# A change to a kernel

A Trainium2 kernel in Tile. Each change is traced through the code before it is run; then its result is given, and at the end why.

## The inputs

From the reference program:

~~~python
D_MODEL = 1024
BATCH = 1
SEQ = 256
DEPTH = 1
D_MIX = D_MODEL
ATTN_HEADS = 8
HEAD_DIM = 64
D_ATTN = ATTN_HEADS * HEAD_DIM
CONV_GROUPS = 8
D_CONV = D_MIX - D_ATTN
CONV_WIDTH = 3
IDX_HEADS = 8
IDX_DIM = 64
MAX_TOPK = 256
Q_BLOCK = 128
PEER_HEADS = 8
PEER_KEYS = 128
PEER_EXPERTS = PEER_KEYS * PEER_KEYS
PEER_HALF = 128
PEER_QDIM = 2 * PEER_HALF
PEER_TOPK = 16
EPS = 1e-6
SPLITS = [D_ATTN, D_ATTN, D_ATTN, D_CONV, D_CONV, D_CONV, IDX_HEADS * IDX_DIM, IDX_DIM, IDX_HEADS]
D_IN = sum(SPLITS)
kernel_name = "hybrid_dsa_shortconv_peer_block"
_drawn_inputs = setup_inputs
def setup_inputs(seed: int = 0) -> dict:
    key = jax.random.key(seed)
    ks = jax.random.split(key, 20)
    f32 = jnp.float32
    nrm = lambda k, shape, s: jax.random.normal(k, shape, f32) * s
    return {
        "x": nrm(ks[0], (BATCH, SEQ, D_MODEL), 1.0),
        "c": nrm(ks[1], (BATCH, D_MODEL), 1.0),
        "norm1_w": 1.0 + nrm(ks[2], (D_MODEL,), 0.02),
        "norm2_w": 1.0 + nrm(ks[3], (D_MODEL,), 0.02),
        "w_ada": nrm(ks[4], (D_MODEL, 6 * D_MODEL), D_MODEL ** -0.5),
        "b_ada": nrm(ks[5], (6 * D_MODEL,), 0.02),
        "w_in": nrm(ks[6], (D_MODEL, D_IN), D_MODEL ** -0.5),
        "q_norm_w": 1.0 + nrm(ks[7], (HEAD_DIM,), 0.02),
        "k_norm_w": 1.0 + nrm(ks[8], (HEAD_DIM,), 0.02),
        "conv_w": nrm(ks[9], (CONV_WIDTH, D_CONV), CONV_WIDTH ** -0.5),
        "conv_b": nrm(ks[10], (D_CONV,), 0.01),
        "attn_out_norm_w": 1.0 + nrm(ks[11], (D_ATTN,), 0.02),
        "conv_out_norm_w": 1.0 + nrm(ks[12], (D_CONV,), 0.02),
        "w_out": nrm(ks[13], (D_MIX, D_MODEL), D_MIX ** -0.5),
        "peer_wq": nrm(ks[14], (D_MODEL, PEER_HEADS * PEER_QDIM), D_MODEL ** -0.5),
        "peer_subkeys": nrm(ks[15], (PEER_HEADS, 2, PEER_KEYS, PEER_HALF), PEER_HALF ** -0.5),
        "peer_u": nrm(ks[16], (PEER_EXPERTS, D_MODEL), D_MODEL ** -0.5),
        "peer_v": nrm(ks[17], (PEER_EXPERTS, D_MODEL), PEER_HEADS ** -0.5),
    }
def setup_inputs(seed=0):
    import zlib
    import numpy as np
    out = dict(_drawn_inputs(seed))
    spreads = {}
    factors = {'norm2_w': 10.736,
     'q_norm_w': 8.0,
     'k_norm_w': 8.0,
     'conv_b': 8.0,
     'attn_out_norm_w': 12.183,
     'conv_out_norm_w': 13.36}
    for name, (base, spread) in spreads.items():
        noise = np.random.default_rng([zlib.crc32(name.encode()), seed]).standard_normal(out[name].shape)
        drawn = base * np.exp(spread * noise) if base else spread * noise
        out[name] = __import__('jax').numpy.asarray(drawn.astype(out[name].dtype))
    for name, factor in factors.items():
        out[name] = (out[name] * factor).astype(out[name].dtype)
    return out
~~~

## The kernel

This version passes the check below. Parts that the changes do not touch are left out, as marked.

~~~python
from contextlib import ExitStack
import numpy as np
import concourse.bass as bass
import concourse.tile as tile
from concourse import mybir
F32 = mybir.dt.float32
F32R = mybir.dt.float32r
I32 = mybir.dt.int32
U32 = mybir.dt.uint32
AF = mybir.ActivationFunctionType
OP = mybir.AluOpType
AX = mybir.AxisListType
PSUM = bass.MemoryType.PSUM
D = 1024
L = 256
KD = D // 128
NT = L // 128
H = 8
HD = 64
EPS = 1e-6
NEG = -3.4028234663852886e38
HID = -1.0e30
IDX_TOPK = 64
IDX_SCALE = (64 ** -0.5) * (8 ** -0.5)
ATT_SCALE = HD ** -0.5
NJ = 128
PAIRS = [16 // (a + 1) for a in range(16)]
NC2 = sum(PAIRS)
GT = 4
AHEAD = 2
BUDGET = 1.4
J0 = 64
ADA_AFTER = {n: 1 for n in (1, 2, 3, 4, 6, 8, 10, 12, 14, 17, 18, 20, 21, 22, 24, 25, 26, 28,
                            29, 30, 31, 32, 33, 34)}
def layout(a):
# ... lines 36 to 42 left out
    cols = [b_ada[1], b_ada[0], a["norm1_w"], b_ada[4], b_ada[3], a["norm2_w"]]
# ... lines 44 to 47 left out
    iw = w[:, :, 3648:3656]
    def stat(z):
        n = z.shape[2] // 128
        return z.reshape(KD, 128, n, 128).transpose(2, 1, 0, 3)
# ... lines 52 to 58 left out
    o["qk_w"] = np.stack([np.tile(a["q_norm_w"], 2), np.tile(a["k_norm_w"], 2)], axis=1)
# ... lines 60 to 67 left out
def flat(ap):
    return ap.rearrange("p a b -> p (a b)")
def body(tc, i, out, dbg=None):
    nc = tc.nc
    ctx = ExitStack()
    def pool(name, bufs=1, **kw):
        return ctx.enter_context(tc.tile_pool(name=name, bufs=bufs, **kw))
    def dump(name, ap):
        if dbg is not None and name in dbg:
            nc.sync.dma_start(out=dbg[name], in_=ap)
# ... lines 78 to 82 left out
    p_mm = pool("p_mm", 2, space=PSUM)
    p_g = pool("p_g", 2, space=PSUM)
    raw_pools = [raws]
    turn = [0]
    def load(src):
        turn[0] += 1
        raw = raw_pools[turn[0] % len(raw_pools)].tile([128, D], F32, name="raw")
        nc.sync.dma_start(out=raw, in_=src)
        return raw
    def split(hi, lo, src):
        nc.scalar.copy(hi, src)
        nc.vector.tensor_tensor(lo, src, hi.bitcast(F32), op=OP.subtract)
    def mm3(ps, a, b, first, last):
        nc.tensor.matmul(ps, a[0], b[0], start=first, stop=False)
        nc.tensor.matmul(ps, a[0], b[1], start=False, stop=False)
        nc.tensor.matmul(ps, a[1], b[0], start=False, stop=last)
# ... lines 99 to 101 left out
    def pump(depth):
        while queue and len(loaded) < depth:
            src, use = queue.pop(0)
            loaded.append((load(src), use))
    def advance():
        pump(1)
        raw, use = loaded.pop(0)
        if use is not None:
            use(raw)
            return
        hi = his.tile([128, D], F32R, name="hi")
        lo = los.tile([128, D], F32R, name="lo")
        split(hi, lo, raw)
        ahead.append((hi, lo))
    def fill(n=AHEAD, depth=1):
        while (queue or loaded) and len(ahead) < n:
            pump(depth)
            advance()
        pump(depth)
    def take():
        fill(1)
        return ahead.pop(0)
    ct = keep.tile([128, KD], F32, name="ct")
    nc.sync.dma_start(out=ct, in_=i["ct"])
    ones = keep.tile([128, 128], F32, name="ones")
    nc.vector.memset(ones, 1.0)
    iota = keep.tile([128, 128], F32, name="iota")
    nc.gpsimd.iota(iota, pattern=[[1, 128]], base=0, channel_multiplier=0,
                   allow_small_or_imprecise_dtypes=True)
    ident = keep.tile([128, 128], F32, name="ident")
    nc.gpsimd.affine_select(out=ident, in_=ones, pattern=[[-1, 128]], compare_op=OP.is_equal,
                            fill=0.0, base=0, channel_multiplier=1)
    eps = keep.tile([128, 1], F32, name="eps")
    nc.vector.memset(eps, EPS)
    sc = keep.tile([128, KD], F32, name="sc")
    xs = keep.tile([128, NT, D], F32, name="xs")
    gate2 = keep.tile([128, D], F32, name="gate2")
    h2h = keep.tile([128, KD, L], F32R, name="h2h")
    h2l = keep.tile([128, KD, L], F32R, name="h2l")
    p1 = ExitStack()
    p1.enter_context(tc.manual_schedule())
    def pool1(name, bufs=1, **kw):
        return p1.enter_context(tc.tile_pool(name=name, bufs=bufs, **kw))
# ... lines 145 to 148 left out
    raw_pools.append(raws1)
    def rstd(dst, ssq, n):
        nc.scalar.activation(out=dst, in_=ssq, func=AF.Sqrt, scale=1.0 / n, bias=eps)
        nc.vector.reciprocal(dst, dst)
    first = [(m, k) for m in (1, 0) for k in range(KD)]
    held = {}
    def ada_load():
        if first:
            mk = first.pop(0)
            held[mk] = load(i["w_ada"][mk])
    ada_load()
    nc.scalar.activation(out=sc, in_=ct, func=AF.Silu)
    for tb in range(NT):
        nc.sync.dma_start(out=xs[:, tb], in_=i["x"][tb * 128:(tb + 1) * 128])
    for _ in range(4):
        ada_load()
    cols = a1.tile([128, 6, KD], F32, name="cols")
    nc.gpsimd.dma_start(out=cols, in_=i["cols"])
    gate1 = a1.tile([128, D], F32, name="gate1")
    nc.gpsimd.memset(gate1, 0.0)
    nc.gpsimd.dma_start(out=gate1[0:1], in_=i["b_gate"][0:1])
    nc.gpsimd.memset(gate2, 0.0)
    nc.gpsimd.dma_start(out=gate2[0:1], in_=i["b_gate"][1:2])
    qkw2 = a1.tile([128, 2], F32, name="qkw2")
    nc.gpsimd.dma_start(out=qkw2, in_=i["qk_w"])
    cw = a1.tile([128, 4, 5], F32, name="cw")
    nc.gpsimd.dma_start(out=cw, in_=i["conv"])
    aow = a1.tile([128, 512], F32, name="aow")
    nc.gpsimd.dma_start(out=aow, in_=i["aow"].broadcast_to([128, 512]))
    def ada_row(acc, k):
        def use(raw):
            nc.vector.scalar_tensor_tensor(acc, raw, sc[:, k:k + 1], acc, op0=OP.mult, op1=OP.add)
        return use
    def fold(col, acc, each=None):
        ps = p_g.tile([128, KD], F32, name="pg")
        for n in range(KD):
            nc.tensor.matmul(ps[:, n:n + 1], acc[:, n * 128:n * 128 + 128], ones[:, 0:1], start=True, stop=True)
        return lambda: nc.vector.tensor_tensor(col, ps, col, op=OP.add)
    def first_row(acc, k):
        def use(raw):
            nc.vector.tensor_scalar(acc, raw, sc[:, k:k + 1], None, op0=OP.mult)
        return use
    acc = [w1.tile([128, D], F32, name=f"acc{m}") for m in range(2)]
    def ada_use(acc, k):
        return (ada_row if k else first_row)(acc, k)
    def ada_scale(m):
        nc.vector.scalar_tensor_tensor(cols[:, m], cols[:, m], 1.0, cols[:, m + 2], op0=OP.add, op1=OP.mult)
    hb = [w1.tile([128, D], F32, name=f"hb{tb}") for tb in range(NT)]
    xr = a1.tile([128, NT], F32, name="xr")
    ss2 = a1.tile([128, NT, 2], F32, name="ss2")
    h1 = [a1.tile([128, KD, L], F32R, name=n) for n in ("h1h", "h1l")]
    e0 = ExitStack()
    hT = e0.enter_context(tc.tile_pool(name="a0", bufs=1)).tile([128, KD, L], F32, name="hT")
    def normed(tb):
        nc.vector.tensor_tensor(xr[:, tb:tb + 1], ss2[:, tb, 0:1], ss2[:, tb, 1:2], op=OP.add)
        rstd(xr[:, tb:tb + 1], xr[:, tb:tb + 1], D)
        for g in range(2):
            s = slice(g * 512, (g + 1) * 512)
            nc.vector.tensor_scalar(hb[tb][:, s], xs[:, tb, s], xr[:, tb:tb + 1], None, op0=OP.mult)
    def sumsq(tb, g):
        s = slice(g * 512, (g + 1) * 512)
        nc.scalar.activation(out=hb[tb][:, s], in_=xs[:, tb, s], func=AF.Square, accum_out=ss2[:, tb, g:g + 1])
    def transposed(tb, use=None):
        for g in range(2):
            pt = p_mm.tile([128, 4, 128], F32, name="mm")
            for k in range(4):
                c = (g * 4 + k) * 128
                nc.tensor.transpose(pt[:, k], hb[tb][:, c:c + 128], ident)
            if use is None:
                nc.scalar.copy(hT[:, g * 4:g * 4 + 4, tb * 128:tb * 128 + 128], pt)
            else:
                use(tb, g, pt)
    folds = []
    for n, (m, k) in enumerate([(m, k) for m in (1, 0) for k in range(KD)]):
        ada_use(acc[m], k)(held.pop((m, k)))
        ada_load()
        if k == KD - 1:
            folds.append(fold(cols[:, 1 - m], acc[m]))
        if n == 2:
            for tb in range(NT):
# ... lines 229 to 234 left out
    W = [(i["w_ik"][0].rearrange("p k c -> p (k c)"), None)]
    W += [(i["w_iq"][n].rearrange("p k c -> p (k c)"), None) for n in range(4)]
    W += [(i["w_kv"][0, u, kh].rearrange("p k c -> p (k c)"), None) for u in range(2) for kh in range(2)]
    W += [(i["w_q"][n].rearrange("p k c -> p (k c)"), None) for n in range(4)]
    W += [(i["w_kv"][1, u, kh].rearrange("p k c -> p (k c)"), None) for u in range(2) for kh in range(2)]
    W += [(i["w_c"][n, z].rearrange("p k c -> p (k c)"), None) for n in range(4) for z in range(3)]
    W += [(i["w_out"][n], None) for n in range(KD)]
    W += [(i["wq"][hp].rearrange("p k c -> p (k c)"), None) for hp in range(16)]
    W += [(i["pu"][j].rearrange("p k c -> p (k c)"), None) for j in range(NJ)]
    ada = [(i["w_ada"][2, k], ada_row(gate1, k)) for k in range(KD)]
    ada += [(i["w_ada"][m, k], ada_use(acc[m - 3], k)) for m in (4, 3) for k in range(KD)]
    for n, w in enumerate(W):
        queue.append(w)
        for _ in range(ADA_AFTER.get(n, 0)):
            queue.append(ada.pop(0))
    assert not ada
    for j in range(NJ):
        if j >= 16 and j % 8 == 0 and j < 80:
            k = (j - 16) // 8
            queue.append((i["w_ada"][5, k], ada_row(gate2, k)))
        queue.append((i["pv"][j], None))
    fill(2, 6)
    for f in folds:
        f()
    ada_scale(0)
    for k in range(KD):
        v = hT[:, k]
        if k % 2 == 0:
            nc.vector.tensor_scalar(v, v, cols[:, 0, k:k + 1], cols[:, 1, k:k + 1], op0=OP.mult, op1=OP.add)
        else:
            nc.scalar.activation(out=v, in_=v, func=AF.Identity, scale=cols[:, 0, k:k + 1],
                                 bias=cols[:, 1, k:k + 1])
        split(h1[0][:, k], h1[1][:, k], v)
    dump("h1h", h1[0].bitcast(F32))
    e0.close()
    wa = pool1("wa", 2)
    a2 = pool1("a2")
    iqT = a1.tile([128, 4, L], F32, name="iqT")
    ikT = a1.tile([128, L], F32, name="ikT")
    iwT = a1.tile([128, L], F32, name="iwT")
    iwt = a1.tile([128, NT, 8], F32, name="iwt")
    kn = a1.tile([128, NT, 512], F32, name="kn")
    vt = a1.tile([128, NT, 512], F32, name="vt")
    kT = a1.tile([128, 4, L], F32, name="kT")
    qT = a1.tile([128, 4, L], F32, name="qT")
    ssk = a1.tile([128, NT, H], F32, name="ssk")
    rk = a1.tile([128, NT, H], F32, name="rk")
    rq = a1.tile([128, NT, H], F32, name="rq")
    qkw = a1.tile([128, 1], F32, name="qkw")
    nc.vector.tensor_scalar(qkw, qkw2[:, 0:1], qkw2[:, 1:2], ATT_SCALE, op0=OP.mult, op1=OP.mult)
    blk = a1.tile([128, 2], F32, name="blk")
    nc.vector.memset(blk, 0.0)
    nc.vector.memset(blk[0:64, 0:1], 1.0)
    nc.vector.memset(blk[64:128, 1:2], 1.0)
    ymh = a1.tile([128, KD, L], F32R, name="ymh")
    yml = a1.tile([128, KD, L], F32R, name="yml")
    yc = a1.tile([128, 4, L], F32, name="yc")
    rc = a1.tile([128, L], F32, name="rc")
    SS = [128 * (tb + 1) for tb in range(NT)]
    TS = [slice(tb * 128, tb * 128 + 128) for tb in range(NT)]
    isc = [a1.tile([128, SS[tb]], F32, name=f"isc{tb}") for tb in range(NT)]
    mb = [a1.tile([128, SS[tb]], F32, name=f"mb{tb}") for tb in range(NT)]
    state = {}
    def four(k):
        pp = (p_g, p_mm)[(k // 2) % 2]
        return pp, ("pg", "mm")[(k // 2) % 2]
    def indexer():
        ps = p_mm.tile([128, NT, 8], F32, name="mm")
        for tb in range(NT):
            nc.tensor.matmul(ps[:, tb], iwT[64:72, TS[tb]], ident[64:72, 64:72], start=True, stop=True)
        nc.vector.tensor_scalar(iwt, ps, IDX_SCALE, None, op0=OP.mult)
        yield
        prev = []
        for hp in range(5):
            cur = []
            if hp < 4:
                n = 0
                for h in (2 * hp, 2 * hp + 1):
                    for tb in range(NT):
                        p = slice((h % 2) * 64, (h % 2) * 64 + 64)
                        pp, tag = four(n)
                        n += 1
                        sp = pp.tile([128, SS[tb]], F32, name=tag)
                        nc.tensor.matmul(sp, iqT[p, hp, TS[tb]], ikT[p, :SS[tb]], start=True, stop=True)
                        cur.append((h, tb, sp))
            nxt = []
            for h, tb, sp in cur:
                rl = wk.tile([128, SS[tb]], F32, name=f"rl{tb}")
                nc.scalar.activation(out=rl, in_=sp, func=AF.Relu)
                nxt.append((h, tb, rl))
            for h, tb, rl in prev:
                if h == 0:
                    nc.vector.tensor_scalar(isc[tb], rl, iwt[:, tb, h:h + 1], None, op0=OP.mult)
                else:
                    nc.vector.scalar_tensor_tensor(isc[tb], rl, iwt[:, tb, h:h + 1], isc[tb],
                                                   op0=OP.mult, op1=OP.add)
            prev = nxt
            yield
        for tb in range(NT):
            nc.gpsimd.affine_select(out=isc[tb], in_=isc[tb], pattern=[[-1, SS[tb]]], compare_op=OP.is_ge,
                                    fill=NEG, base=tb * 128, channel_multiplier=1)
        yield
        mx = [a1.tile([128, 8], F32, name=f"mx{tb}") for tb in range(NT)]
        work = [a1.tile([128, SS[tb]], F32, name=f"work{tb}") for tb in range(NT)]
        cur = isc
        for r in range(IDX_TOPK // 8):
            for tb in range(NT):
                nc.vector.max(out=mx[tb], in_=cur[tb])
            for tb in range(NT):
                nc.vector.match_replace(out=work[tb], in_to_replace=mx[tb], in_values=cur[tb], imm_value=NEG)
            cur = work
            if r % 3:
                yield
        for tb in range(NT):
            nc.vector.tensor_tensor(mb[tb], work[tb], isc[tb], op=OP.is_equal)
        for tb in range(NT):
            nc.vector.tensor_scalar(mb[tb], mb[tb], HID, None, op0=OP.mult)
        state["mask"] = True
        yield
    def norms():
        rstd(rk, ssk, HD)
        rstd(rq, state["pq"], HD)
        for tb in range(NT):
            kv = kn[:, tb].rearrange("p (h d) -> p h d", d=64)
            nc.vector.tensor_tensor(kv, kv, rk[:, tb, :, None].to_broadcast([128, H, HD]), op=OP.mult)
        yield
        for tb in range(NT):
            pt = p_mm.tile([128, 4, 128], F32, name="mm")
            for n in range(4):
                nc.tensor.transpose(pt[:, n], kn[:, tb, n * 128:n * 128 + 128], ident)
            nc.scalar.activation(out=kT[:, :, TS[tb]], in_=pt, func=AF.Copy, scale=qkw)
        yield
    mxs = a1.tile([128, NT, H], F32, name="mxs")
    rs = a1.tile([128, NT, H], F32, name="rs")
    ssa = a1.tile([128, NT], F32, name="ssa")
    ra = a1.tile([128, NT], F32, name="ra")
    nm = a1.tile([128, NT, H], F32, name="nm")
    yas = []
    def attend(tb):
        S, t = SS[tb], TS[tb]
        ml = a2.tile([128, H, S], F32, name=f"ml{tb}")
        for g in range(2):
            for n in range(4):
                h = g * 4 + n
                p = slice((h % 2) * 64, (h % 2) * 64 + 64)
                pp, tag = four(n)
                sp = pp.tile([128, S], F32, name=tag)
                nc.tensor.matmul(sp, qT[p, h // 2, t], kT[p, h // 2, :S], start=True, stop=True)
                nc.vector.tensor_tensor_reduce(out=ml[:, h], in0=sp, in1=mb[tb], scale=1.0, scalar=NEG,
                                               op0=OP.add, op1=OP.max, accum_out=mxs[:, tb, h:h + 1])
            yield
        nc.vector.scalar_tensor_tensor(nm[:, tb], mxs[:, tb], -1.0, rq[:, tb], op0=OP.mult, op1=OP.mult)
        for h in range(H):
            nc.scalar.activation(out=ml[:, h], in_=ml[:, h], func=AF.Exp, scale=rq[:, tb, h:h + 1],
                                 bias=nm[:, tb, h:h + 1], accum_out=rs[:, tb, h:h + 1])
            if h % 2:
                yield
        nc.vector.reciprocal(rs[:, tb], rs[:, tb])
        pts = []
        for g in range(2):
            for sb in range(tb + 1):
                pt = p_mm.tile([128, 4, 128], F32, name="mm")
                for n in range(4):
                    nc.tensor.transpose(pt[:, n], ml[:, g * 4 + n, sb * 128:sb * 128 + 128], ident)
                sT = wa.tile([128, 4, 128], F32, name=f"sT{tb}{sb}")
                nc.scalar.copy(sT, pt)
                pts.append(sT)
            yield
        po = p_g.tile([128, H, HD], F32, name="pg")
        for h in range(H):
            for sb in range(tb + 1):
                nc.tensor.matmul(po[:, h], pts[(h // 4) * (tb + 1) + sb][:, h % 4],
                                 vt[:, sb, h * 64:h * 64 + 64], start=sb == 0, stop=sb == tb)
        ya = wa.tile([128, H, HD], F32, name="ya")
        nc.vector.tensor_tensor(ya, po, rs[:, tb, :, None].to_broadcast([128, H, HD]), op=OP.mult)
        yield
        sq = wk.tile([128, 512], F32, name="sq")
        nc.scalar.activation(out=sq, in_=flat(ya), func=AF.Square, accum_out=ssa[:, tb:tb + 1])
        yas.append(ya)
        yield
    def attend_out():
        rstd(ra, ssa, 512)
        for tb in range(NT):
            nc.vector.scalar_tensor_tensor(flat(yas[tb]), flat(yas[tb]), ra[:, tb:tb + 1], aow,
                                           op0=OP.mult, op1=OP.mult)
        yield
        for tb in range(NT):
            pt = p_mm.tile([128, 4, 128], F32, name="mm")
            for n in range(4):
                nc.tensor.transpose(pt[:, n], flat(yas[tb])[:, n * 128:n * 128 + 128], ident)
            split(ymh[:, 0:4, TS[tb]], yml[:, 0:4, TS[tb]], pt)
        yield
    def ev_copy(dst):
        def f(ps):
            nc.scalar.copy(dst, ps[0])
        return f
    def ev_ik(ps):
        nc.scalar.copy(ikT[0:64], ps[0][0:64])
        nc.scalar.copy(ikT[64:128], ps[0][0:64])
        nc.scalar.copy(iwT[64:72], ps[0][64:72])
    def ev_k(u):
        def f(ps):
            for tb in range(NT):
                dst = kn[:, tb, u * 256:u * 256 + 256]
                nc.scalar.copy(dst, ps[tb])
                sq = wk.tile([128, 4, 64], F32, name="sq")
                nc.scalar.activation(out=flat(sq), in_=dst, func=AF.Square)
                nc.vector.tensor_reduce(out=ssk[:, tb, u * 4:u * 4 + 4], in_=sq, axis=AX.X, op=OP.add)
        return f
    def ev_v(u):
        def f(ps):
            for tb in range(NT):
                nc.scalar.copy(vt[:, tb, u * 256:u * 256 + 256], ps[tb])
        return f
    def ev_q(n):
        def f(ps):
            nc.scalar.copy(qT[:, n], ps[0])
            sq = wk.tile([128, L], F32, name="sq")
            nc.scalar.activation(out=sq, in_=ps[0], func=AF.Square)
            if n == 0:
                state["pq"] = p_acc.tile([128, NT, H], F32, name="acc")
            def stat():
                for tb in range(NT):
                    nc.tensor.matmul(state["pq"][:, tb, 2 * n:2 * n + 2], sq[:, TS[tb]], blk,
                                     start=True, stop=True)
            state["stat"] = stat
        return f
    def ev_cc(n):
        def f(ps):
            state["cc"] = wk.tile([128, L], F32, name="cc")
            nc.scalar.copy(state["cc"], ps[0])
            state["up"] = wk.tile([128, L + 2], F32, name="up")
            nc.gpsimd.memset(state["up"][:, 0:2], 0.0)
        return f
    def ev_cx(n):
        def f(ps):
            up = state["up"]
            nc.vector.tensor_tensor(up[:, 2:], ps[0], state["cc"], op=OP.mult)
            y = yc[:, n]
            nc.vector.tensor_scalar(y, up[:, 0:L], cw[:, n, 0:1], cw[:, n, 3:4], op0=OP.mult, op1=OP.add)
            for j in range(1, 3):
                nc.vector.scalar_tensor_tensor(y, up[:, j:j + L], cw[:, n, j:j + 1], y, op0=OP.mult, op1=OP.add)
        return f
    def ev_cb(n):
        def f(ps):
            y = yc[:, n]
            nc.vector.tensor_tensor(y, ps[0], y, op=OP.mult)
            sq = wk.tile([128, L], F32, name="sq")
            nc.scalar.activation(out=sq, in_=y, func=AF.Square)
            if n == 0:
                state["pss"] = p_acc.tile([128, L], F32, name="acc")
            def stat():
                nc.tensor.matmul(state["pss"], ones, sq, start=n == 0, stop=n == 3)
            state["stat"] = stat
        return f
    def mm_T(ps, w, half):
        for k in range(half * 4, half * 4 + 4):
            s = slice(k * 128, k * 128 + 128)
            mm3(ps[0], (w[0][:, s], w[1][:, s]), (h1[0][:, k], h1[1][:, k]), k == 0, k == KD - 1)
    def mm_kv(kh):
        def f(ps, w, half):
            for k4 in range(half * 2, half * 2 + 2):
                k = kh * 4 + k4
                s = slice(k4 * 256, k4 * 256 + 256)
                for tb in range(NT):
                    mm3(ps[tb], (h1[0][:, k, TS[tb]], h1[1][:, k, TS[tb]]), (w[0][:, s], w[1][:, s]),
                        k == 0, k == KD - 1)
        return f
    jobs = [(mm_T, 1, ev_ik)]
    jobs += [(mm_T, 1, ev_copy(iqT[:, n])) for n in range(4)]
    for u in range(2):
        jobs += [(mm_kv(0), 2, None), (mm_kv(1), 0, ev_k(u))]
    jobs += [(mm_T, 1, ev_q(n)) for n in range(4)]
    for u in range(2):
        jobs += [(mm_kv(0), 2, None), (mm_kv(1), 0, ev_v(u))]
    for n in range(4):
        jobs += [(mm_T, 1, ev_cc(n)), (mm_T, 1, ev_cx(n)), (mm_T, 1, ev_cb(n))]
    side = []
    starts = {5: indexer(), 14: norms()}
    pend = None
    ps = None
    mid = None
    late = []
    for n, (mm, banks, ev) in enumerate(jobs):
        if n in starts:
            side.append(starts[n])
        if state.pop("mask", False):
            late += [attend(0), attend(1)]
        w = take()
        fill(AHEAD, 6)
        if banks:
            ps = [p_acc.tile([128, 256], F32, name="acc") for _ in range(banks)]
        mm(ps, w, 0)
        stat = state.pop("stat", None)
        if stat is not None:
            stat()
        if late and next(late[0], 0) == 0:
            late.pop(0)
        mm(ps, w, 1)
        if pend is not None:
            pend()
        pend = (lambda ev=ev, ps=ps: ev(ps)) if ev is not None else None
        if len(late) > 1 and next(late[1], 0) == 0:
            late.pop(1)
        for z in list(side):
            if next(z, 0) == 0:
                side.remove(z)
    pend()
    def row_done(acc):
        for n in range(2):
            s = slice(n * 512, (n + 1) * 512)
            ps = p_mm.tile([128, 512], F32, name="mm")
            nc.tensor.matmul(ps, ones, acc[:, s], start=True, stop=True)
            nc.scalar.copy(acc[:, s], ps)
    def conv_out():
        rstd(rc, state["pss"], 512)
        for n in range(4):
            y = yc[:, n]
            nc.vector.tensor_tensor(y, y, rc, op=OP.mult)
            nc.scalar.activation(out=ymh[:, 4 + n], in_=y, func=AF.Copy, scale=cw[:, n, 4:5])
            nc.vector.scalar_tensor_tensor(yml[:, 4 + n], y, cw[:, n, 4:5], ymh[:, 4 + n].bitcast(F32),
                                           op0=OP.mult, op1=OP.subtract)
    state.pop("stat")()
    while late:
        for z in list(late):
            if next(z, 0) == 0:
                late.remove(z)
    for _ in attend_out():
        pass
    conv_out()
    row_done(gate1)
    po = [[p_acc.tile([128, 512], F32, name="acc") for _ in range(2)] for _ in range(NT)]
    def out_proj(n, tb, w, ds=(0, 1)):
        k = n
        t = TS[tb]
        for d in ds:
            s = slice(d * 512, d * 512 + 512)
            mm3(po[tb][d], (ymh[:, k, t], yml[:, k, t]), (w[0][:, s], w[1][:, s]), n == 0, n == KD - 1)
    ws = {}
    for n in range(KD):
        ws[n] = take()
        fill(min(AHEAD, KD - 1 - n), 6)
        if n < KD - 2:
            for tb in range(NT):
                out_proj(n, tb, ws[n])
    dump("ymh", ymh.bitcast(F32))
    def after(tb):
        for d in range(2):
            s = slice(d * 512, d * 512 + 512)
            tmp = wa.tile([128, 512], F32, name="tmp", tag="ya")
            nc.vector.tensor_tensor(tmp, po[tb][d], gate1[:, s], op=OP.mult)
            nc.vector.tensor_tensor(xs[:, tb, s], xs[:, tb, s], tmp, op=OP.add)
            sumsq(tb, d)
    for m in (4, 3):
        fold(cols[:, 7 - m], acc[m - 3])()
    ada_scale(3)
    def second(tb, g, pt):
        v = wa.tile([128, 4, 128], F32, name="v", tag="sT00")
        for z in range(4):
            k = g * 4 + z
            if z % 2:
                nc.scalar.activation(out=v[:, z], in_=pt[:, z], func=AF.Identity, scale=cols[:, 3, k:k + 1],
                                     bias=cols[:, 4, k:k + 1])
            else:
                nc.vector.tensor_scalar(v[:, z], pt[:, z], cols[:, 3, k:k + 1], cols[:, 4, k:k + 1],
                                        op0=OP.mult, op1=OP.add)
        s = (slice(None), slice(g * 4, g * 4 + 4), TS[tb])
        split(h2h[s], h2l[s], v)
    for tb in range(NT):
        for d in range(2):
            for n in range(KD - 2, KD):
                out_proj(n, tb, ws[n], (d,))
        after(tb)
        if tb == 0:
            normed(tb)
    transposed(0, second)
    normed(1)
    transposed(1, second)
    dump("x1", xs)
    dump("h2h", h2h.bitcast(F32))
    raw_pools.pop()
    fill(AHEAD)
    p1.close()
    B0 = pool("B0").tile([128, NJ // 2, L], F32, name="B0")
    tr = pool("tr")
    gw = pool("gw", 2)
    Ti = tr.tile([128, L], F32, name="Ti")
    Tj = tr.tile([128, L], F32, name="Tj")
    Tg = tr.tile([128, L], F32, name="Tg")
    p2 = ExitStack()
    r1 = p2.enter_context(tc.tile_pool(name="r1", bufs=1))
    r2 = p2.enter_context(tc.tile_pool(name="r2", bufs=2))
    def retrieve():
        skT = r1.tile([128, 16, 128], F32, name="skT")
        nc.scalar.dma_start(out=skT, in_=i["sk"])
        v16 = [r1.tile([128, 16, 16], F32, name=f"v16{tb}") for tb in range(NT)]
        x16 = [r1.tile([128, 16, 16], U32, name=f"x16{tb}") for tb in range(NT)]
        def top16(items, tag):
# ... lines 633 to 637 left out
            for n, (c, v, x) in enumerate(items):
                w = r2.tile([128, c.shape[-1]], F32, name=f"{tag}{n}")
                nc.vector.match_replace(out=w, in_to_replace=v[:, 0:8], in_values=c, imm_value=NEG)
                ws.append(w)
            for w, (c, v, x) in zip(ws, items):
                nc.vector.max(out=v[:, 8:16], in_=w)
            for w, (c, v, x) in zip(ws, items):
                nc.vector.max_index(out=x[:, 8:16], in_max=v[:, 8:16], in_values=w)
        def stage1(hp, sg):
            top16([(sg[:, tb], v16[tb][:, hp], x16[tb][:, hp]) for tb in range(NT)], "wv")
        def scores(hp, pqT):
            ps = p_acc.tile([128, NT, 128], F32, name="acc")
            for tb in range(NT):
                nc.tensor.matmul(ps[:, tb], pqT[:, tb * 128:tb * 128 + 128], skT[:, hp], start=True, stop=True)
            sg = r2.tile([128, NT, 128], F32, name="sg", bufs=10)
            nc.scalar.copy(sg, ps)
            todo.append((hp, sg))
        todo = []
        prev = None
        for hp in range(16):
            w = take()
            fill()
            ps = p_mm.tile([128, L], F32, name="mm")
            for k in range(KD):
                s = slice(k * 128, k * 128 + 128)
                mm3(ps, (w[0][:, s], w[1][:, s]), (h2h[:, k], h2l[:, k]), k == 0, k == KD - 1)
                if k == 3 and prev is not None:
                    scores(hp - 1, prev)
            prev = r2.tile([128, L], F32, name="pqT")
            nc.scalar.copy(prev, ps)
            if hp > 2 and hp % 3:
                stage1(*todo.pop(0))
        scores(15, prev)
        yield 0
# ... lines 672 to 674 left out
        TB = range(NT)
        vv = [v16[tb].rearrange("p (h z) k -> p h z k", z=2) for tb in TB]
        xf = [r1.tile([128, 16, 16], F32, name=f"xf{tb}") for tb in TB]
        xv = [z.rearrange("p (h z) k -> p h z k", z=2) for z in xf]
        for tb in TB:
            nc.vector.tensor_copy(xf[tb], x16[tb])
        for tb in TB:
            nc.vector.tensor_scalar(xv[tb][:, :, 0], xv[tb][:, :, 0], 128.0, None, op0=OP.mult)
        yield 1.2
        cv = [r1.tile([128, H, NC2], F32, name=f"cv{tb}") for tb in TB]
        ce = [r1.tile([128, H, NC2], F32, name=f"ce{tb}") for tb in TB]
# ... lines 686 to 709 left out
        tv = [r1.tile([128, H, 16], F32, name=f"tv{tb}") for tb in TB]
        tx = [r1.tile([128, H, 16], U32, name=f"tx{tb}") for tb in TB]
# ... lines 712 to 714 left out
        tf = [r1.tile([128, H, 16], F32, name=f"tf{tb}") for tb in TB]
        gg = [r1.tile([128, H, 16], F32, name=f"gg{tb}") for tb in TB]
        gs = [r1.tile([128, H], F32, name=f"gs{tb}") for tb in TB]
        ef = [r1.tile([128, H, 16], F32, name=f"ef{tb}") for tb in TB]
        for tb in TB:
# ... lines 720 to 723 left out
        for tb in TB:
            for h in range(H):
                for k in range(16):
                    ju = r2.tile([128, NC2], F32, name="ju")
# ... lines 728 to 735 left out
            ei = r1.tile([128, 128], I32, name="ei")
            nc.vector.tensor_copy(ei, flat(ef[tb]))
            yield 0.8
            ih = r1.tile([128, 128], I32, name="ih")
            nc.vector.tensor_scalar(ih, ei, 7, None, op0=OP.arith_shift_right)
            nc.vector.tensor_scalar(ei, ei, 127, None, op0=OP.bitwise_and)
            fi = r1.tile([128, 2, 128], F32, name="fi")
            nc.vector.tensor_copy(fi[:, 0], ih)
            nc.vector.tensor_copy(fi[:, 1], ei)
            pt = p_acc.tile([128, 3, 128], F32, name="acc")
# ... lines 746 to 754 left out
    def Bj(j):
        return B0[:, j] if j < NJ // 2 else B1[:, j - NJ // 2]
    def u_tile(j, done):
        w = take()
        fill()
        ps = p_mm.tile([128, L], F32, name="mm")
# ... lines 761 to 766 left out
        if done > 0:
            ge = gw.tile([128, L], F32, name="ge")
            nc.scalar.activation(out=ge[:, :done], in_=ps[:, :done], func=AF.Gelu_apprx_tanh)
            nc.vector.tensor_tensor(b[:, :done], b[:, :done], ge[:, :done], op=OP.mult)
    def g_tile(g, j):
        ps = p_g.tile([128, GT, 128], F32, name="pg")
        oi = gw.tile([128, GT, 128], F32, name="oi")
        oj = gw.tile([128, GT, 128], F32, name="oj")
# ... lines 775 to 781 left out
        hb = NJ // 2
# ... lines 783 to 799 left out
    for _ in gen:
# ... lines 801 to 803 left out
    B1 = pool("B1").tile([128, NJ // 2, L], F32, name="B1")
# ... lines 805 to 811 left out
    po = [[p_acc.tile([128, 512], F32, name="acc") for _ in range(2)] for _ in range(NT)]
    for j in range(NJ):
        v = take()
        fill()
        wh = gw.tile([128, L], F32R, name="wh", tag="oi")
        wl = gw.tile([128, L], F32R, name="wl", tag="oj")
        split(wh, wl, Bj(j))
        for tb in range(NT):
# ... lines 820 to 825 left out
    for tb in range(NT):
        for d in range(2):
            s = slice(d * 512, d * 512 + 512)
            tmp = gw.tile([128, 512], F32, name="oj")
# ... lines 830 to 833 left out
def kernel(**inputs):
# ... lines 835 to 838 left out
    for name, a in layout({n: np.asarray(z) for n, z in inputs.items()}).items():
        arrays[f"in_{name}_dram"] = a
        ins[name] = nc.dram_tensor(f"in_{name}_dram", a.shape, mybir.dt.from_np(a.dtype),
                                   kind="ExternalInput").ap()
    out = nc.dram_tensor("out_0_dram", (L, D), F32, kind="ExternalOutput").ap()
# ... lines 844 to 848 left out
~~~

## The check

Each version is built for the chip and then run in the instruction-level simulator with its race detector on. The run must end, and the outputs must be finite and agree with the reference within bounds. A version can fail by a data race, a semaphore race, a deadlock, NaN or inf, wrong values, a read of memory that it has not written, or a refusal by the build. The simulator fills memory that was never written with NaN and refuses most reads of bytes that still belong to an earlier tile. Tile gives a tile its slot at its first write; tiles of one tag take their slots in the order in which the code first writes them, while other ready work may be reordered; a deadlock over slots is found when the kernel is built. The race detector takes semaphore waits and drains, with what follows from them, as order. Queue order serves between TensorE's matmuls and transposes, except in the row-tile case below; on another engine it does not order a compute instruction's write after an earlier compute instruction's read, whatever the distance. It also counts as data races, when nothing orders them, two engines on one PSUM bank and 32-partition quadrant, reads included; two matmuls from different row tiles of one tiling mode into one bank and quadrant; and two Pool instructions in which different Q7 cores both read or both write the same 16 partitions, the cores being counted from each operand's start partition. A wait on an engine's compute instruction covers its earlier compute instructions. Most reads of SBUF or PSUM bytes last written under another tensor's name are refused, padding included.

## Change 1, to the kernel above

~~~diff
--- before.py
+++ after.py
@@ -208,16 +208,13 @@
     def sumsq(tb, g):
         s = slice(g * 512, (g + 1) * 512)
         nc.scalar.activation(out=hb[tb][:, s], in_=xs[:, tb, s], func=AF.Square, accum_out=ss2[:, tb, g:g + 1])
-    def transposed(tb, use=None):
+    def transposed(tb):
         for g in range(2):
             pt = p_mm.tile([128, 4, 128], F32, name="mm")
             for k in range(4):
                 c = (g * 4 + k) * 128
                 nc.tensor.transpose(pt[:, k], hb[tb][:, c:c + 128], ident)
-            if use is None:
-                nc.scalar.copy(hT[:, g * 4:g * 4 + 4, tb * 128:tb * 128 + 128], pt)
-            else:
-                use(tb, g, pt)
+            nc.scalar.copy(hT[:, g * 4:g * 4 + 4, tb * 128:tb * 128 + 128], pt)
     folds = []
     for n, (m, k) in enumerate([(m, k) for m in (1, 0) for k in range(KD)]):
         ada_use(acc[m], k)(held.pop((m, k)))
@@ -236,9 +233,9 @@
     W += [(i["w_iq"][n].rearrange("p k c -> p (k c)"), None) for n in range(4)]
     W += [(i["w_kv"][0, u, kh].rearrange("p k c -> p (k c)"), None) for u in range(2) for kh in range(2)]
     W += [(i["w_q"][n].rearrange("p k c -> p (k c)"), None) for n in range(4)]
+    W += [(i["w_c"][n, z].rearrange("p k c -> p (k c)"), None) for n in range(4) for z in range(3)]
     W += [(i["w_kv"][1, u, kh].rearrange("p k c -> p (k c)"), None) for u in range(2) for kh in range(2)]
-    W += [(i["w_c"][n, z].rearrange("p k c -> p (k c)"), None) for n in range(4) for z in range(3)]
-    W += [(i["w_out"][n], None) for n in range(KD)]
+    W += [(i["w_out"][(n + 4) % KD], None) for n in range(KD)]
     W += [(i["wq"][hp].rearrange("p k c -> p (k c)"), None) for hp in range(16)]
     W += [(i["pu"][j].rearrange("p k c -> p (k c)"), None) for j in range(NJ)]
     ada = [(i["w_ada"][2, k], ada_row(gate1, k)) for k in range(KD)]
@@ -423,6 +420,21 @@
             for n in range(4):
                 nc.tensor.transpose(pt[:, n], flat(yas[tb])[:, n * 128:n * 128 + 128], ident)
             split(ymh[:, 0:4, TS[tb]], yml[:, 0:4, TS[tb]], pt)
+        yield
+    def conv_out():
+        yield
+        nc.scalar.activation(out=rc, in_=state["pss"], func=AF.Sqrt, scale=1.0 / 512, bias=eps)
+        nc.vector.reciprocal(rc, rc)
+        yield
+        for n in range(4):
+            y = yc[:, n]
+            nc.vector.tensor_tensor(y, y, rc, op=OP.mult)
+            nc.scalar.activation(out=ymh[:, 4 + n], in_=y, func=AF.Copy, scale=cw[:, n, 4:5])
+            if n % 2:
+                yield
+        for n in range(4):
+            nc.vector.scalar_tensor_tensor(yml[:, 4 + n], yc[:, n], cw[:, n, 4:5], ymh[:, 4 + n].bitcast(F32),
+                                           op0=OP.mult, op1=OP.subtract)
         yield
     def ev_copy(dst):
         def f(ps):
@@ -505,21 +517,24 @@
     for u in range(2):
         jobs += [(mm_kv(0), 2, None), (mm_kv(1), 0, ev_k(u))]
     jobs += [(mm_T, 1, ev_q(n)) for n in range(4)]
+    for n in range(4):
+        jobs += [(mm_T, 1, ev_cc(n)), (mm_T, 1, ev_cx(n)), (mm_T, 1, ev_cb(n))]
     for u in range(2):
         jobs += [(mm_kv(0), 2, None), (mm_kv(1), 0, ev_v(u))]
-    for n in range(4):
-        jobs += [(mm_T, 1, ev_cc(n)), (mm_T, 1, ev_cx(n)), (mm_T, 1, ev_cb(n))]
     side = []
-    starts = {5: indexer(), 14: norms()}
+    starts = {5: indexer(), 14: norms(), 25: conv_out()}
     pend = None
     ps = None
     mid = None
-    late = []
+    late = {}
+    def step(tb):
+        if tb in late and next(late[tb], 0) == 0:
+            late.pop(tb)
     for n, (mm, banks, ev) in enumerate(jobs):
         if n in starts:
             side.append(starts[n])
         if state.pop("mask", False):
-            late += [attend(0), attend(1)]
+            late[0], late[1] = attend(0), attend(1)
         w = take()
         fill(AHEAD, 6)
         if banks:
@@ -528,14 +543,12 @@
         stat = state.pop("stat", None)
         if stat is not None:
             stat()
-        if late and next(late[0], 0) == 0:
-            late.pop(0)
+        step(0)
         mm(ps, w, 1)
         if pend is not None:
             pend()
         pend = (lambda ev=ev, ps=ps: ev(ps)) if ev is not None else None
-        if len(late) > 1 and next(late[1], 0) == 0:
-            late.pop(1)
+        step(1)
         for z in list(side):
             if next(z, 0) == 0:
                 side.remove(z)
@@ -546,37 +559,28 @@
             ps = p_mm.tile([128, 512], F32, name="mm")
             nc.tensor.matmul(ps, ones, acc[:, s], start=True, stop=True)
             nc.scalar.copy(acc[:, s], ps)
-    def conv_out():
-        rstd(rc, state["pss"], 512)
-        for n in range(4):
-            y = yc[:, n]
-            nc.vector.tensor_tensor(y, y, rc, op=OP.mult)
-            nc.scalar.activation(out=ymh[:, 4 + n], in_=y, func=AF.Copy, scale=cw[:, n, 4:5])
-            nc.vector.scalar_tensor_tensor(yml[:, 4 + n], y, cw[:, n, 4:5], ymh[:, 4 + n].bitcast(F32),
-                                           op0=OP.mult, op1=OP.subtract)
-    state.pop("stat")()
-    while late:
-        for z in list(late):
-            if next(z, 0) == 0:
-                late.remove(z)
-    for _ in attend_out():
-        pass
-    conv_out()
-    row_done(gate1)
     po = [[p_acc.tile([128, 512], F32, name="acc") for _ in range(2)] for _ in range(NT)]
     def out_proj(n, tb, w, ds=(0, 1)):
-        k = n
+        k = (n + 4) % KD
         t = TS[tb]
         for d in ds:
             s = slice(d * 512, d * 512 + 512)
             mm3(po[tb][d], (ymh[:, k, t], yml[:, k, t]), (w[0][:, s], w[1][:, s]), n == 0, n == KD - 1)
     ws = {}
+    fin = None
     for n in range(KD):
         ws[n] = take()
         fill(min(AHEAD, KD - 1 - n), 6)
         if n < KD - 2:
             for tb in range(NT):
                 out_proj(n, tb, ws[n])
+                step(tb)
+        if n == 0:
+            row_done(gate1)
+        if not late and fin is None:
+            fin = attend_out()
+        if fin is not None:
+            next(fin, None)
     dump("ymh", ymh.bitcast(F32))
     def after(tb):
         for d in range(2):
@@ -588,18 +592,31 @@
     for m in (4, 3):
         fold(cols[:, 7 - m], acc[m - 3])()
     ada_scale(3)
-    def second(tb, g, pt):
-        v = wa.tile([128, 4, 128], F32, name="v", tag="sT00")
-        for z in range(4):
-            k = g * 4 + z
-            if z % 2:
-                nc.scalar.activation(out=v[:, z], in_=pt[:, z], func=AF.Identity, scale=cols[:, 3, k:k + 1],
-                                     bias=cols[:, 4, k:k + 1])
-            else:
-                nc.vector.tensor_scalar(v[:, z], pt[:, z], cols[:, 3, k:k + 1], cols[:, 4, k:k + 1],
-                                        op0=OP.mult, op1=OP.add)
-        s = (slice(None), slice(g * 4, g * 4 + 4), TS[tb])
-        split(h2h[s], h2l[s], v)
+    def second(tb):
+        vs = []
+        pts = []
+        for g in range(2):
+            pt = (p_mm, p_g)[g].tile([128, 4, 128], F32, name=("mm", "pg")[g])
+            for k in range(4):
+                c = (g * 4 + k) * 128
+                nc.tensor.transpose(pt[:, k], hb[tb][:, c:c + 128], ident)
+            pts.append(pt)
+        for g in (1, 0):
+            v = wa.tile([128, 4, 128], F32, name="v", tag="sT00")
+            for z in range(4):
+                k = g * 4 + z
+                if g:
+                    nc.scalar.activation(out=v[:, z], in_=pts[g][:, z], func=AF.Identity,
+                                         scale=cols[:, 3, k:k + 1], bias=cols[:, 4, k:k + 1])
+                else:
+                    nc.vector.tensor_scalar(v[:, z], pts[g][:, z], cols[:, 3, k:k + 1], cols[:, 4, k:k + 1],
+                                            op0=OP.mult, op1=OP.add)
+            vs.append((g, v))
+        yield
+        for g, v in reversed(vs):
+            s = (slice(None), slice(g * 4, g * 4 + 4), TS[tb])
+            split(h2h[s], h2l[s], v)
+        yield
     for tb in range(NT):
         for d in range(2):
             for n in range(KD - 2, KD):
@@ -607,9 +624,12 @@
         after(tb)
         if tb == 0:
             normed(tb)
-    transposed(0, second)
+    gens = [second(tb) for tb in range(NT)]
+    next(gens[0])
     normed(1)
-    transposed(1, second)
+    next(gens[0])
+    next(gens[1])
+    next(gens[1])
     dump("x1", xs)
     dump("h2h", h2h.bitcast(F32))
     raw_pools.pop()
~~~

### Trace

1. Hunks in order.
- `transposed` loses its `use` branch. It still writes `hT` through `p_mm` tag "mm".
- `W` moves the twelve `w_c` tiles ahead of the four `w_kv[1]` tiles, and `w_out` is rotated by 4.
- `conv_out` becomes a generator touching `rc`, `yc`, `ymh[:,4:8]`, `yml[:,4:8]` and `state["pss"]`.
- `jobs` puts the conv jobs before the V jobs, and `starts` gains `25: conv_out()`.
- `late` becomes a dict with `step(tb)`.
- The drain block before `po` is removed: `state.pop("stat")()`, `while late`, `attend_out`, `conv_out` and `row_done`.
- `out_proj` uses `k = (n + 4) % KD`; its loop steps `late`, `row_done(gate1)` and `attend_out`.
- `second` becomes a generator using `p_mm` and `p_g` tiles and two `v` tiles of tag "sT00".

2. Do weights and jobs still pair? `W`: 0 ik, 1-4 iq, 5-8 kv[0], 9-12 q, 13-24 w_c, 25-28 kv[1]. `jobs`: 0 ik, 1-4 iq, 5-8 K, 9-12 Q, 13-24 cc/cx/cb, 25-28 V. That is 29 of each, in one order. `w_out[(n+4)%8]` meets `k=(n+4)%8`, with `start` at n==0 and `stop` at n==7, so the sum has the same eight terms. This closes on the matching index expressions.

3. When does the mask appear? `indexer` enters at n=5 and gets one `next` per trip.
- n=5: `iwt`. n=6..10: the five `hp` trips. n=11: `affine_select`.
- The r loop yields at r=1,2,4,5,7, which is n=12,13,14,15,16.
- n=17: `state["mask"] = True`.
So `late[0], late[1] = attend(0), attend(1)` runs at the top of n=18, and `step(0)` first runs there.

4. Are `kT`, `qT` and `rq` ready at n=18? `ev_q(3)` is job 12, evicted at n=13, and its `stat` runs mid-trip at n=14. `norms` takes its first step at the end of n=14, after that `stat`, and writes `kT` at n=15. All precede n=18. Closed by `stat()` standing before the side loop.

5. What does `attend(0)` do on each step?
- n=18, 19: score groups g=0 and g=1.
- n=20..23: Exp, yielding after h=1,3,5,7.
- n=24, 25: the transposes for g=0 and g=1.
- n=26: `po` matmuls with `vt[:, sb, h * 64:h * 64 + 64]`, sb=0, h=0..7.

The only writer of `vt` is `ev_v(u)`: `nc.scalar.copy(vt[:, tb, u * 256:u * 256 + 256], ps[tb])`. `ev_v(0)` belongs to job 26, becomes `pend` at the end of n=26 and is called at n=27. `ev_v(1)` belongs to job 28 and is called by the `pend()` after the loop. So at n=26 the `po` matmuls read all 512 columns of `vt[:,0]` before any write of `vt` is issued.

6. Could a dependency rescue step 5? In program order the read comes first, so the later copies can only be held behind the read as write-after-read. No RAW edge is possible from a write that follows. `attend(1)` also reaches its ninth step at n=26, through `step(1)`, and reads `vt[:,0]` and `vt[:,1]`, equally unwritten. In the old order V was jobs 13-16, with its last eviction at n=17, well before this point. The fault stands: a read of memory never written, or of bytes left by an earlier tile in that area.

7. Does `conv_out` finish? It enters `side` at n=25.
- n=25: the bare first `yield`.
- n=26: `rc` from `state["pss"]`. `ev_cb(3)` is job 24, evicted at n=25, and its `stat` runs mid n=26, before the side loop, so `pss` is complete.
- n=27: `y` and `ymh` for 0,1. n=28: the same for 2,3, then `yield`.

The loop ends at n=28. The `yml[:, 4 + n]` writes come after that yield. Is `side` stepped later? The only `next` over `side` is inside the jobs loop; after it come `pend()`, `po` and the `out_proj` loop, which steps `late` and `fin` only. The `yml[:,4:8]` writes are never issued.

8. Who reads them? `out_proj(0, tb, ws[0])` has k=4, so `mm3` uses `yml[:, 4, t]` as `a[1]`. At that point `attend_out` has not written any of `yml` either. This is a second certain read of unwritten bytes, later in program order than step 5.

9. Removed `state.pop("stat")()`: the last conv `stat` is now popped at n=26. V jobs set no `stat`, so nothing is lost. This one closes.

10. `late` and `fin`: both attends have eleven steps, n=18..28, so `late` is empty before `out_proj`. `fin` is created at n=0. Its first step does `ra`, `aow` and yields; its second, at n=1, writes `ymh[:,0:4]` and `yml[:,0:4]`. Their first reader is n=4 (k=0), which is later. `row_done(gate1)` at n=0 precedes `after`, the reader of `gate1`. Both close.

11. PSUM slots for "acc": at n=25 the live tiles are `pss`, job 24's `ps` and two new ones; by n=27 `pss` and job 24's tile have been read. The buffer count of `p_acc` is left out, so no total is formed. The next `po` takes four after `pend()`.

12. `second`: `pts` take one p_mm and one p_g tile per tb. The `v` tiles use tag "sT00" in `wa` (two bufs), two per tb, and `split` reads both before `next(gens[1])` writes new ones. ScalarE and VectorE read different banks here, since g=1 is "pg" and g=0 is "mm". `split` sends `v` from SBUF. No fault found.

13. Weighing: the `vt` read at n=26 is fixed by generator counts and occurs on every schedule; the missing `yml[:,4:8]` writes are equally certain but met later. Both are reads of memory that was never written. A builder objection to a tile read before its first write, or a NaN reported downstream, is a smaller possibility. The forecast is a failure by reading unwritten memory, first at the `po` matmuls of `attend(0)`.

Verdict before the run: it reads memory that it has not written, or goes out of bounds (chance of passing: 3 in 100).

### Result

The version read memory that it had not written, or went out of bounds.

~~~text
RuntimeError: Attempt to read data for sbuf tensor vt_300 (id: 63) accessed memory that's uninitialized
~~~

## Trying a fix

Step 5 found it: `vt_300` is `vt`, which the ninth steps of both attends read at n=26, before `ev_v(0)` at n=27 and `ev_v(1)` after the loop. Step 7's missing `yml[:, 4:8]` writes need mending too. The attends must stop at eight steps in the loop.

~~~diff
--- before.py
+++ after.py
@@ -431,5 +431,5 @@
             nc.vector.tensor_tensor(y, y, rc, op=OP.mult)
             nc.scalar.activation(out=ymh[:, 4 + n], in_=y, func=AF.Copy, scale=cw[:, n, 4:5])
-            if n % 2:
+            if n == 1:
                 yield
         for n in range(4):
@@ -534,5 +534,5 @@
         if n in starts:
             side.append(starts[n])
-        if state.pop("mask", False):
+        if n >= len(jobs) - 8 and state.pop("mask", False):
             late[0], late[1] = attend(0), attend(1)
         w = take()
~~~

Attention starts at n=21, takes eight steps by n=28, and reads `vt` in `out_proj` trip 0, after `pend()`. Both attends end in trip 2, where `attend_out` starts; trip 3 writes `ymh[:, 0:4]` and `yml[:, 0:4]`, one trip before their first reader. `conv_out` writes `yml[:, 4:8]` at n=28. `pss` is still read at n=26. Left-out buffer counts and a hidden fault in `second` remain the risks. Chance of passing: 88 in 100.

The patched version passed the check.

The pass confirms both `vt` evictions issue before `po`, and the values agree; the patched version was not run on a chip. The patch cures both faults. It gives up the attends' overlap with n=18 to 20, delaying score, Exp and transpose steps that need no `vt`; by the code a hold before `po` in `attend` would spare them. No run tested the `conv_out` hunk alone, so its need rests on the code.

## Why change 1 failed

The deciding rule comes from the code and the message: Tile orders conflicting accesses to a tile as written and cannot supply a later write to an earlier read. V's earlier place in `jobs` protected the `po` matmuls. For `yml[:, 4:8]` the rule is that a generator's writes exist only once it is stepped past them; the old `conv_out()` was a plain call. A chip would be harmed too, since the matmul would consume whatever bytes lay there.

The trace in hindsight. Step 5 decided it, with the count from step 3; the recount agrees. Step 7's second fault is real by the code, though the first message does not reach it; the patched version mends it by yielding only at n == 1 in the `ymh` loop, so the fourth step reaches the `yml` writes. The result settles step 13's doubt between a refused read, a builder objection and a NaN. Step 11 left the `p_acc` count open because its line is left out; the first message comes from the run, so the build had found no deadlock over slots, and the patched version passed as well. Step 10's counts hold for the failing version; in the patched one `late` empties at trip 2 of the `out_proj` loop, and `ymh[:, 0:4]` is written at trip 3.

To carry over. When jobs are reordered beside generators advanced once per trip, recount for each generator the trip that first reads a buffer against the trip that evicts it. Check too that each generator has been stepped past its writes before its results are read.
